# A change to a kernel

A Trainium2 kernel in raw Bass. Each change is traced through the code before it is run; then its result is given, and at the end why.

## The inputs

From the reference program:

~~~python
D_MODEL = 1024
BATCH = 1
SEQ = 512
DEPTH = 2
N_A = DEPTH // 2
N_B = DEPTH - N_A
HEAD_DIM = 64
MEM_LEN = 256
N_MEM_HEADS = 4
MEM_WIDTH = N_MEM_HEADS * HEAD_DIM
MIX_WIDTH = D_MODEL - MEM_WIDTH
CONV_CH = MIX_WIDTH
CONV_WIDTH = 31
N_FOX_HEADS = MIX_WIDTH // HEAD_DIM
D_FF = 2816
FFN_CONV_WIDTH = 3
BLOCK_Q = 128
RMS_EPS = 1e-6
LN_EPS = 1e-5
GRID_W = 64
CHUNK = 128
Q_BLOCK = 128
D_A = D_MODEL // 2
H_A = 8
HD_A = D_A // H_A
D_B = D_MODEL // 2
H_B = D_B // HEAD_DIM
KV_HEADS = 2
Q_PER_KV = H_B // KV_HEADS
D_KV = KV_HEADS * HEAD_DIM
ROPE_AXIS_DIM = HEAD_DIM // 2
ROPE_THETA = 10000.0
EPS = 1e-6
SPLITS = (D_A, D_A, D_A, D_B, D_KV, D_KV, D_B)
D_IN = sum(SPLITS)
D_MIX = D_A + D_B
_drawn_inputs = setup_inputs
def setup_inputs(seed=0):
    out = dict(first_inputs(seed))
    for name, value in second_inputs(seed + 1).items():
        if name != "x":
            out[name + "_2"] = value
    return out
def setup_inputs(seed=0):
    import zlib
    import numpy as np
    out = dict(_drawn_inputs(seed))
    spreads = {}
    factors = {'ln_b': 2.724, 'g_mem': 6.029, 'ln_a_b_2': 3.948, 'q_norm_g_2': 8.0, 'k_norm_g_2': 8.0}
    for name, (base, spread) in spreads.items():
        noise = np.random.default_rng([zlib.crc32(name.encode()), seed]).standard_normal(out[name].shape)
        drawn = base * np.exp(spread * noise) if base else spread * noise
        out[name] = __import__('jax').numpy.asarray(drawn.astype(out[name].dtype))
    for name, factor in factors.items():
        out[name] = (out[name] * factor).astype(out[name].dtype)
    return out
~~~

## The kernel

This version passes the check below. Parts that the changes do not touch are left out, as marked.

~~~python
from contextlib import ExitStack
import concourse.bass as bass
from concourse import mybir
P = 128
T = 512
TM = 256
D = 1024
KT = D // P
HD = 64
# ... lines 10 to 16 stand in the diff
FT = DFF // P
QT = T // P
UNIT = KT * P
SLOTS = 4
AHEAD = SLOTS - 1
# ... lines 22 to 33 left out
U_GLU = 0
U_QM0 = U_GLU + 2 * MT
U_MEM = U_QM0 + 2
U_OUT0 = U_MEM + 8
# ... lines 38 to 50 left out
    for first in (U_DN0, U_DN1):
# ... lines 52 to 54 left out
PARAMS = {}
def _place_params():
    at = 0
    for name, n in (("g_mix0", KT), ("g_mix1", KT), ("b_glu", 2 * MT), ("w_dw_a", MT * CW), ("b_dw_a", MT),
                    ("ln_g", MT), ("ln_b", MT), ("g_kv", KT), ("b_f", 1), ("g_mem", KT), ("g_ffn0", KT),
                    ("g_ffn1", KT), ("w_dw_f0", 2 * FT * 3), ("w_dw_f1", 2 * FT * 3), ("b_dw_f0", 2 * FT),
                    ("b_dw_f1", 2 * FT), ("g_final", KT), ("pre_g0", KT), ("pre_g1", KT), ("post_g0", KT),
                    ("post_g1", KT), ("lna_g0", AT), ("lna_g1", AT), ("lna_b0", AT), ("lna_b1", AT),
                    ("qn0", 1), ("qn1", 1), ("kn0", 1), ("kn1", 1)):
        PARAMS[name] = at
# ... lines 65 to 70 stand in the diff
    def did(self, ins):
        self.n += 1
        ins.then_inc(self.sem, 1)
        return ins
    def wait(self):
        self.engine.wait_ge(self.sem, self.at + self.n)
    def link(self, ins):
        self.did(ins)
        self.wait()
def two_blocks(nc, wstream, xT, memT, params, consts, rope, wsT, sbT, out):
    f32, f32r, bf16 = mybir.dt.float32, mybir.dt.float32r, mybir.dt.bfloat16
# ... lines 82 to 85 left out
    MUL, ADD, SUB = ALU.mult, ALU.add, ALU.subtract
    ctx = ExitStack()
    with ctx:
        start = (nc.sbuf_base + 31) // 32 * 32
        cursor = [start]
        def put(name, shape, dt, at=None):
            size = 4 if dt != bf16 else 2
            for n in shape[1:]:
                size *= n
            size = (size + 31) // 32 * 32
            where = cursor[0] if at is None else at
            if at is None:
                cursor[0] += size
            return nc.alloc_sbuf_tensor_at(name, shape, dt, offset=where)
        x = put("x", [P, KT, T], f32)
        xs_hi = put("xs_hi", [P, KT, T], f32r)
        xs_lo = put("xs_lo", [P, KT, T], f32r)
        raw = [put(f"raw{s}", [P, UNIT], f32) for s in range(SLOTS)]
# ... lines 104 to 115 left out
        rstd = put("rstd", [P, T], f32)
        sq_sum = put("sq_sum", [P, T], f32)
        mem_kv1 = put("mem_kv1", [P, 4, TM], f32)
        small = put("small", [P, 64], f32)
        small_m = put("small_m", [P, 64], f32)
        small_t = put("small_t", [P, 64], f32)
# ... lines 122 to 128 stand in the diff
        h0 = cursor[0]
        def region():
            at = [h0]
            def take(name, shape, dt=f32):
                n = 4
                for m in shape[1:]:
                    n *= m
                t = put(name, shape, dt, at[0])
# ... lines 137 to 147 stand in the diff
        hid_hi = take("hid_hi", [P, FT, T], f32r)
        hid_lo = take("hid_lo", [P, FT, T], f32r)
        take = region()
        memx = take("memx", [P, KT, TM])
        mem_hi = take("mem_hi", [P, KT, TM], f32r)
        mem_lo = take("mem_lo", [P, KT, TM], f32r)
        glu = take("glu", [P, MT, T + CW - 1])
        conv = take("conv", [P, MT, T])
# ... lines 156 to 168 stand in the diff
        kf = take("kf", [P, MT, T])
        vst = [take(f"vst{i}", [P, T]) for i in range(2)]
        vf = take("vf", [P, QT, MIX])
        qm1 = take("qm1", [P, 2, T])
        vm1 = take("vm1", [P, 2, TM])
        pt1 = [take(f"pt1_{i}", [P, QT, T]) for i in range(2)]
        fl = [take(f"fl{i}", [P, T]) for i in range(4)]
        take = region()
# ... lines 177 to 192 left out
        bank = [ctx.enter_context(nc.psum_tensor(f"bank{i}", [P, T], f32)) for i in range(8)]
        acc = bank[0:2]
        b_stat, b_cast = bank[2], bank[3]
        b_s = [bank[0], bank[1], bank[4], bank[5]]
# ... lines 197 to 207 stand in the diff
        unit_hi = sem("unit_hi")
        unit_lo = sem("unit_lo")
        unit_used = sem("unit_used")
        acc_free = sem("acc_free")
        consts_b = sem("consts_b")
        split_hi = sem("split_hi")
        split_lo = sem("split_lo")
        squared = sem("squared")
        sq_added = sem("sq_added")
# ... lines 217 to 220 left out
        x_new = sem("x_new")
        sum_up = sem("sum_up")
        dve_did = sem("dve_did")
# ... lines 224 to 234 stand in the diff
        s_act = sem("s_act")
        s_cent = sem("s_cent")
        vt_up = sem("vt_up")
# ... lines 238 to 288 left out
        (SP_A, SP_YA, SP_F0, SP_KV, SP_Q, SP_YF, SP_F1, SP_C0, SP_YC0, SP_C1, SP_YC1) = range(11)
# ... lines 290 to 314 left out
        STATS = ["x", "mem", "ln", "f0", "b", "f1", "fin", "pre0", "qk0", "ln0", "post0", "pre1", "qk1", "ln1", "post1"]
# ... lines 316 to 321 left out
        X_FIN, X_C0, X_C1 = range(3)
        VT_M0, VT_F, VT_M1, VT_C0, VT_C1, VT_END = 0, 2, 2 + MT, 4 + MT, 5 + MT, 6 + MT
        block = ctx.enter_context(nc.Block())
# ... lines 325 to 337 stand in the diff
                    sp.wait_ge(unit_lo, g * SLOTS + s - SLOTS + 1)
                    sp.dma_start(raw[s][:], wstream[g * SLOTS + s]).then_inc(unit_in[s], 16)
            for u in range(groups * SLOTS, UNITS):
                sp.wait_ge(unit_lo, u - SLOTS + 1)
                sp.dma_start(raw[u % SLOTS][:], wstream[u]).then_inc(unit_in[u % SLOTS], 16)
            for m in range(KT):
                sp.wait_ge(x_new, KT * X_C1 + m + 1)
                sp.dma_start(out[:, m, :], x[:, m, :]).then_inc(out_done, 16)
            sp.wait_ge(out_done, 16 * KT)
        @block.gpsimd
        def _(pool):
            def low(s, u):
                pool.wait_ge(unit_hi, u + 1)
                nc.gpsimd.tensor_tensor(w_lo[s][:].rearrange("p k c -> p (k c)"), raw[s][:],
                                        w_hi[s][:].rearrange("p k c -> p (k c)").bitcast(f32),
                                        SUB).then_inc(unit_lo, 1)
            def scale_probs(a):
                for i in range(a.n):
# ... lines 356 to 358 left out
                    nc.gpsimd.tensor_scalar(prob[b % 3][:, 0:nk], prob[b % 3][:, 0:nk], rinv[:, b % 4:b % 4 + 1],
                                            1.0, MUL, MUL).then_inc(at_p, 1)
            def lows(first, end):
                n = (end - first) // SLOTS
                if n >= 2:
                    with pool.Fori(0, n) as g:
                        for j in range(SLOTS):
                            low((first + j) % SLOTS, g * SLOTS + first + j)
# ... lines 367 to 373 stand in the diff
            scale_probs(att_m1)
            lows(U_OUT1 + AHEAD, U_IN2 + IN2_UNITS + AHEAD)
            scale_probs(att_g[0])
            lows(U_IN2 + IN2_UNITS + AHEAD, U_IN2 + L2_UNITS + IN2_UNITS + AHEAD)
            scale_probs(att_g[1])
            lows(U_IN2 + L2_UNITS + IN2_UNITS + AHEAD, UNITS)
        @block.scalar
        def _(act):
            A = nc.scalar.activation
            own = Tally(act_did, act)
            def high(u, g=0):
                s = u % SLOTS
                if u >= SLOTS:
                    act.wait_ge(unit_used, g * SLOTS + (u - SLOTS + 1))
                act.wait_ge(unit_in[s], g * 16 + (u // SLOTS + 1) * 16)
                A(w_hi[s][:].rearrange("p k c -> p (k c)"), raw[s][:], ACT.Copy).then_inc(unit_hi, 1)
            def high_for(step):
                u = step + AHEAD
                if u < UNITS:
                    high(u)
            def split(no, gain, source, ready=None):
                for k in range(KT):
# ... lines 396 to 398 left out
                    A(xs_hi[:, k, :], source(k), ACT.Copy, **kw).then_inc(split_hi, 1)
            def square(name, k, source):
# ... lines 401 to 403 left out
                A(sq[(base + k) % 2][:], source, ACT.Square).then_inc(squared, 1)
            def residual(first, name):
                for m in range(KT):
                    high_for(first + m)
                    act.wait_ge(acc_free, accs_before(first + m) + 1)
# ... lines 409 to 422 left out
            def out_high(a):
                def hook(p):
                    act.wait_ge(at_o, 2 * (a.p0 + p) + 2)
                    A(xs_hi[:, a.tile0 + p, :], b_o[(a.p0 + p) % 2][:], ACT.Copy).then_inc(split_hi, 1)
                return hook
            def values_down(no, dst, src_bank):
                act.wait_ge(vt_up, no + 1)
                A(dst, src_bank, ACT.Copy).then_inc(vt_down, 1)
            def ffn(l, up, dn, name):
                acc0 = accs_before(up)
                pairs0 = l * FT
                w0, b0 = PARAMS[f"w_dw_f{l}"], PARAMS[f"b_dw_f{l}"]
                with act.Fori(0, FT // 2) as g:
                    for j in range(2):
# ... lines 437 to 441 left out
                        for e, (src, dst) in enumerate(((u_g, t_g), (u_v, t_v))):
                            act.wait_ge(acc_free, g * 4 + (acc0 + 2 * j + e + 1))
# ... lines 444 to 446 left out
                            A(dst[:], src[:, 2:T + 2], ACT.Identity, scale=par[:, bass.ds(ch * 3 + (w0 + 2), 1)],
                              bias=par[:, bass.ds(ch + b0, 1)]).then_inc(tap0, 1)
                        act.wait_ge(taps, n * 2 + 1)
                        A(t_g[:], t_g[:], ACT.Silu).then_inc(silu_g, 1)
                        act.wait_ge(h_mul, n + 1)
                        A(hid_hi[:, pair, :], t_g[:], ACT.Copy).then_inc(h_hi, 1)
                for m in range(KT):
                    for c in range(DOWN_PER_TILE):
                        high_for(dn + m * DOWN_PER_TILE + c)
                    act.wait_ge(acc_free, accs_before(dn) + m + 1)
# ... lines 457 to 490 stand in the diff
                        act.wait_ge(sq_added, norm_at["mem"][1] + k - 1)
# ... lines 492 to 510 stand in the diff
                        square("ln", t, conv[:, t, :])
            for t in range(2):
                values_down(VT_M0 + t, vm0[:, :, t * P:(t + 1) * P],
                            b_vt[t][:, 0:TM].rearrange("p (k c) -> p k c", c=P))
            attend(att_m0, out_high(att_m0))
            for t in range(MT):
                act.wait_ge(s_norm, t + 1)
                own.link(A(conv[:, t, :], conv[:, t, :], ACT.Silu, scale=col("ln_g", t), bias=col("ln_b", t)))
                A(xs_hi[:, t, :], conv[:, t, :], ACT.Copy).then_inc(split_hi, 1)
            residual(U_OUT0, "f0")
# ... lines 521 to 529 left out
            act.wait_ge(unit_used, U_Q)
            split(SP_Q, "g_mix1", lambda k: x[:, k, :])
            F = slice(0, N_FOX)
            act.wait_ge(acc_free, accs_before(U_Q))
            A(fl[1][F, :], fl[0][F, :], ACT.Abs, bias=par[F, PARAMS["b_f"]:PARAMS["b_f"] + 1]).then_inc(f_act, 1)
            act.wait_ge(f_act, 1)
            A(fl[1][F, :], fl[1][F, :], ACT.Exp, scale=-1.0).then_inc(f_act, 1)
            act.wait_ge(f_act, 2)
            A(fl[1][F, :], fl[1][F, :], ACT.Ln, bias=1.0).then_inc(f_act, 1)
# ... lines 539 to 548 left out
            for l in range(2):
# ... lines 550 to 560 left out
                for j in range(IN2_UNITS):
                    high_for(u0 + j)
                    act.wait_ge(acc_free, a0 + j + 1)
                    if j < 5:
                        A(sq_qk[:, j, :], qk[:, j, :], ACT.Square).then_inc(q_sq, 1)
                        A(qk[:, j, :], qk[:, j, :], ACT.Copy,
                          scale=col(f"qn{l}" if j < 4 else f"kn{l}")).then_inc(q_gain, 1)
# ... lines 568 to 573 left out
                    if j == 15:
                        for t in range(AT):
                            act.wait_ge(s_norm, MT + AT * l + t + 1)
                            A(va[:, t, :], va[:, t, :], ACT.Identity, scale=col(f"lna_g{l}", t),
                              bias=col(f"lna_b{l}", t)).then_inc(s_act, 1)
# ... lines 579 to 600 left out
        def _(dve):
# ... lines 602 to 606 left out
            def scaled(dst, u, width=T, by=None, factor=None, bank=None):
                src = take_acc(u, accs_before(u))
                if bank is not None:
                    src = bank
                by = rstd if by is None else by
                p = dst.shape[0]
                if factor is None:
                    V.tensor_tensor(dst, src[0:p, 0:width], by[0:p, 0:width], MUL).then_inc(acc_free, 1)
                else:
                    V.scalar_tensor_tensor(out=dst, in0=src[0:p, 0:width], scalar=factor, in1=by[0:p, 0:width],
                                           op0=MUL, op1=MUL).then_inc(acc_free, 1)
# ... lines 618 to 655 left out
            def spread(name, dst, width=T):
                dve.wait_ge(cast_up, cast_no[name] + 1)
                V.tensor_copy(dst[:, 0:width], b_cast[:, 0:width]).then_inc(cast_down, 1)
                dve.wait_ge(cast_down, cast_no[name] + 1)
# ... lines 660 to 694 left out
            def out_low(a, no):
                def hook(p):
                    k = a.tile0 + p
                    nth = p if no == SP_YA else k
                    dve.wait_ge(split_hi, KT * no + nth + 1)
                    V.tensor_tensor(xs_lo[:, k, :], b_o[(a.p0 + p) % 2][:], xs_hi[:, k, :].bitcast(f32),
                                    SUB).then_inc(split_lo, 1)
                return hook
            def ffn(l, up, dn, name):
                acc0 = accs_before(up)
                pairs0 = l * FT
                w0 = PARAMS[f"w_dw_f{l}"]
# ... lines 707 to 709 left out
                with dve.Fori(0, FT // 2) as g:
                    for j in range(2):
                        pair = g * 2 + j
                        n = g * 2 + (pairs0 + j)
                        for e, dst in enumerate((u_g, u_v)):
                            dve.wait_ge(unit_used, g * 4 + (up + 2 * j + e + 1))
                            V.tensor_tensor(dst[:, 2:T + 2], acc[(acc0 + e) % 2][:], rstd[:], MUL).then_inc(acc_free, 1)
                        for e, (src, dst) in enumerate(((u_g, t_g), (u_v, t_v))):
                            ch = pair + e * FT
                            dve.wait_ge(tap0, n * 2 + (e + 1))
                            V.scalar_tensor_tensor(out=dst[:], in0=src[:, 1:1 + T],
                                                   scalar=par[:, bass.ds(ch * 3 + (w0 + 1), 1)], in1=dst[:],
                                                   op0=MUL, op1=ADD).then_inc(tap_mid, 1)
                            dve.wait_ge(tap_mid, n * 2 + (e + 1))
                            V.scalar_tensor_tensor(out=dst[:], in0=src[:, 0:T],
                                                   scalar=par[:, bass.ds(ch * 3 + w0, 1)], in1=dst[:],
                                                   op0=MUL, op1=ADD).then_inc(taps, 1)
                        dve.wait_ge(taps, n * 2 + 2)
                        dve.wait_ge(silu_g, n + 1)
                        V.tensor_tensor(t_g[:], t_g[:], t_v[:], MUL).then_inc(h_mul, 1)
                        dve.wait_ge(h_hi, n + 1)
                        V.tensor_tensor(hid_lo[:, pair, :], t_g[:], hid_hi[:, pair, :].bitcast(f32),
                                        SUB).then_inc(h_lo, 1)
                for m in range(KT):
                    dve.wait_ge(unit_used, dn + (m + 1) * DOWN_PER_TILE)
                    V.tensor_tensor(x[:, m, :], x[:, m, :], acc[(accs_before(dn) + m) % 2][:],
                                    ADD).then_inc(acc_free, 1)
                    add_square(name, m)
            def layer_norm(name, base, src, n):
                dve.wait_ge(sum_up, base[0] + 1)
                for t in range(n):
                    V.scalar_tensor_tensor(out=src[:, t, :], in0=b_vt[1][:], scalar=-1.0 / (n * P), in1=src[:, t, :],
                                           op0=MUL, op1=ADD).then_inc(s_cent, 1)
            def partial_sum(src, n, last):
                own.link(V.tensor_tensor(chan_sum[:], src[:, 0, :], src[:, 1, :], ADD))
                for t in range(2, n):
                    if t < n - 1:
# ... lines 747 to 779 stand in the diff
                elif t < MT - 1:
# ... lines 781 to 789 stand in the diff
                    for k in range(KT):
                        mem_low(k)
                dve.wait_ge(glu_ok, t + 1)
                for tap in range(DVE_TAPS):
                    c = chain[tap % 2][:]
                    window, weight = glu[:, t, tap:tap + T], col("w_dw_a", t * CW + tap)
                    if tap < 2:
                        own.did(V.tensor_scalar(c, window, weight, None, MUL))
# ... lines 798 to 803 stand in the diff
                    for k in range(KT):
                        base = norm_at["mem"][1]
                        dve.wait_ge(squared, base + k + 1)
                        if k == 0:
                            V.tensor_copy(sqm_sum[:], sqm[k % 2][:]).then_inc(sq_added, 1)
                        else:
                            dve.wait_ge(sq_added, base + k)
# ... lines 811 to 826 stand in the diff
                if t < MT:
                    V.tensor_tensor(conv[:, t, :], conv[:, t, :], rstd[:], MUL).then_inc(s_norm, 1)
                if t >= 2:
                    dve.wait_ge(split_hi, KT * SP_YA + t + 1)
                    V.tensor_tensor(xs_lo[:, t - 2, :], conv[:, t - 2, :], xs_hi[:, t - 2, :].bitcast(f32),
                                    SUB).then_inc(split_lo, 1)
            residual(U_OUT0, "f0")
            split(SP_F0, "g_ffn0", lambda k: x[:, k, :])
            invert("f0")
            spread("f0", rstd)
# ... lines 837 to 848 left out
            dve.wait_ge(acc_free, accs_before(U_Q))
# ... lines 850 to 855 left out
            V.tensor_tensor_scan(fl[3][F, :], fl[2][F, :], fl[0][F, :], 0.0, MUL, ADD).then_inc(f_done, 1)
# ... lines 857 to 886 left out
            for l in range(2):
# ... lines 888 to 892 left out
                for j in range(IN2_UNITS):
                    dst = (qk[:, j, :] if j < 5 else vch[:] if j == 5 else va[:, j - 6, :] if j < 10
# ... lines 895 to 940 left out
                def low(p):
                    dve.wait_ge(split_hi, KT * no + AT + p + 1)
                    V.tensor_tensor(xs_lo[:, AT + p, :], gb[:, p, :], xs_hi[:, AT + p, :].bitcast(f32),
                                    SUB).then_inc(split_lo, 1)
                def gated(p):
                    dve.wait_ge(at_o, 2 * (att_g[l].p0 + p) + 2)
                    dve.wait_ge(gb_silu, AT * l + p + 1)
                    V.tensor_tensor(gb[:, p, :], b_o[(att_g[l].p0 + p) % 2][:], gb[:, p, :], MUL).then_inc(yb_ok, 1)
# ... lines 949 to 952 left out
                for m in range(KT):
                    u = u0 + IN2_UNITS + m
                    src = take_acc(u, accs_before(u))
                    V.tensor_copy(o_sb(m), src[:]).then_inc(acc_free, 1)
                    add_square(f"post{l}", m)
                invert(f"post{l}")
                def post(k, by):
                    own.link(V.scalar_tensor_tensor(out=o_sb(k), in0=o_sb(k), scalar=col(f"post_g{l}", k), in1=by[:],
                                                    op0=MUL, op1=MUL))
                    V.tensor_tensor(x[:, k, :], x[:, k, :], o_sb(k), ADD).then_inc(x_new, 1)
                enter(l + 1, f"post{l}", post)
        @block.tensor
        def _(pe):
            MM = nc.tensor.matmul
            def products(dst, slot, k, hi, lo, start, stop):
                MM(dst, w_hi[slot][:, k, :], hi, start=start, stop=False)
                MM(dst, w_hi[slot][:, k, :], lo, start=False, stop=False)
                return MM(dst, w_lo[slot][:, k, :], hi, start=False, stop=stop)
            def unit(u, a, hi=xs_hi, lo=xs_lo, width=T, first=None, hook=None, g=0, first_sem=None, lead=0):
                slot = u % SLOTS
                pe.wait_ge(unit_lo, g * SLOTS + (u + 1))
                if a >= 2:
                    pe.wait_ge(acc_free, g * SLOTS + (a - 1))
                for k in range(KT):
# ... lines 977 to 984 stand in the diff
                    pe.wait_ge(unit_lo, u + e + 1)
                pe.wait_ge(acc_free, a)
                for k in range(KT):
                    pe.wait_ge(split_lo, first + k + 1)
                    for e in range(2):
                        last = products(acc[(a + e) % 2][:], (u + e) % SLOTS, k, xs_hi[:, k, :], xs_lo[:, k, :],
                                        k == 0, k == KT - 1)
                        if k == KT - 1:
                            last.then_inc(unit_used, 1)
                stat(name)
                pe.wait_ge(unit_lo, u + 3)
                for k in range(KT):
                    last = products(b_s[2][:], (u + 2) % SLOTS, k, xs_hi[:, k, :], xs_lo[:, k, :],
# ... lines 998 to 1000 left out
                last.then_inc(unit_used, 1)
            def stat(name, src=sq_sum, tiles=QT):
                _, base = norm_at[name]
                count = NORMS[norm_at[name][0]][1]
                pe.wait_ge(sq_added, base + count)
                n = stat_no[name]
                if n:
                    pe.wait_ge(stat_inv, n)
                for q in range(tiles):
                    last = MM(b_stat[:, q:q + 1], src[:, q * P:(q + 1) * P], ones[:, 0:1], start=True, stop=True)
                last.then_inc(stat_up, 1)
            def cast(name, tiles=QT):
                c = cast_no[name]
                pe.wait_ge(stat_inv, stat_no[name] + 1)
                if c:
                    pe.wait_ge(cast_down, c)
                for q in range(tiles):
                    last = MM(b_cast[:, q * P:(q + 1) * P], small[:, q:q + 1].to_broadcast([P, P]), ident,
                              start=True, stop=True)
                last.then_inc(cast_up, 1)
            def values_up(no, src, parts):
# ... lines 1022 to 1024 left out
                for q in range(parts):
                    last = nc.tensor.transpose(b[:, q * P:(q + 1) * P], src[:, q * P:(q + 1) * P], ident)
                last.then_inc(vt_up, 1)
            def attend(a):
                def scores(i):
# ... lines 1030 to 1034 left out
                    dst = b_s[b % 4][:, 0:nk]
                    last = MM(dst, a.q_of(h, qt), a.k_of(h, nk), start=True, stop=not a.causal)
                    if a.causal:
                        MM(dst, ident[0:N_FOX, h:h + 1].to_broadcast([N_FOX, P]), a.gates[0:N_FOX, 0:nk],
                           start=False, stop=False)
                        last = MM(b_s[b % 4][:, nk - P:nk], ident_b[:], mask_b[:], start=False, stop=True)
                    last.then_inc(at_s, 1)
                def transposes(i):
# ... lines 1043 to 1046 left out
                    for k in range(keys_of(a, i % QT) // P):
                        last = nc.tensor.transpose(b_t[b % 2][:, k * P:(k + 1) * P],
                                                   prob[b % 3][:, k * P:(k + 1) * P], ident)
                    last.then_inc(at_t, 1)
                def output(h):
# ... lines 1052 to 1059 left out
                    for k in range(nt):
                        q0 = k * P if a.causal else 0
                        last = MM(b_o[p % 2][half(h), q0:T], a.v_of(h, k), a.pt[h % 2][:, k, q0:T],
                                  start=(k == 0), stop=(k == nt - 1))
                    last.then_inc(at_o, 1)
# ... lines 1065 to 1071 left out
                        output(i // QT - 1)
                output(a.heads - 1)
            def ffn(l, up, dn, name, no):
                a0 = accs_before(up)
# ... lines 1076 to 1084 stand in the diff
                        unit(up + j, a0 + j, g=g)
                a0 = accs_before(dn)
                with pe.Fori(0, 2) as g:
                    for m in range(4):
                        pe.wait_ge(acc_free, g * 4 + (a0 + m - 1))
                        for c in range(DOWN_PER_TILE):
# ... lines 1091 to 1093 left out
                            pe.wait_ge(unit_lo, g * (4 * DOWN_PER_TILE) + (u + 1))
                            for k in range(KT):
                                t = c * KT + k
                                if t < FT:
# ... lines 1098 to 1132 stand in the diff
            pe.wait_ge(vt_down, VT_M0 + 2)
            pe.wait_ge(cast_down, cast_no["ln"] + 1)
            attend(att_m0)
            pe.wait_ge(at_exp, att_m0.i0 + att_m0.n)
            for m in range(KT):
                unit(U_OUT0 + m, accs_before(U_OUT0 + m), first=KT * SP_YA if m == 0 else None, lead=KT - MT)
# ... lines 1139 to 1145 stand in the diff
                    values_up(VT_F + t, vst[t % 2], QT)
            for j in range(KT):
                unit(U_Q + j, accs_before(U_Q + j), first=KT * SP_Q if j == 0 else None)
            pe.wait_ge(acc_free, accs_before(U_OUT1))
            pe.wait_ge(vt_down, VT_M1)
            for t in range(2):
                values_up(VT_M1 + t, mem_kv1[:, 2 + t, :], 2)
# ... lines 1153 to 1163 left out
            for l in range(2):
                u0 = U_IN2 + l * L2_UNITS
                a0 = accs_before(u0)
                for j in range(IN2_UNITS):
# ... lines 1168 to 1171 left out
                    if 6 <= j < 11:
# ... lines 1173 to 1176 left out
                        MM(b_s[2 + t % 2][:], rotm, qk[:, t, :], start=True, stop=True).then_inc(rot_up, 1)
                    if j == 7:
# ... lines 1179 to 1181 left out
                        for t in range(5):
                            for q in range(QT):
                                c = 2 * (t * QT + q)
                                last = MM(b_stat[:, c:c + 2], sq_qk[:, t, q * P:(q + 1) * P], headsel,
# ... lines 1186 to 1190 left out
                    if 9 <= j < 14:
# ... lines 1192 to 1194 left out
                        for q in range(QT):
                            for h in range(2):
                                c = 2 * (t * QT + q) + h
                                last = MM(b_cast[HD * h:HD * (h + 1), q * P:(q + 1) * P],
# ... lines 1199 to 1207 left out
                    if j in (16, 17):
                        pe.wait_ge(s_act, AT * (l + 1))
                        pe.wait_ge(vt_down, VT_C0 + l + 1)
                        for c in (2 * (j - 16), 2 * (j - 16) + 1):
# ... lines 1212 to 1214 left out
                            for t in range(AT):
                                last = nc.tensor.transpose(b_vt[c % 2][:, t * P:(t + 1) * P],
                                                           va[:, t, c * P:(c + 1) * P], ident)
                            last.then_inc(tok_up, 1)
                    if j >= 18:
# ... lines 1220 to 1225 left out
                        for c in range(QT):
                            for h in range(2):
                                last = MM(b_s[2 + t % 2][HD * h:HD * (h + 1), c * P:(c + 1) * P],
# ... lines 1229 to 1236 left out
                for m in range(KT):
                    unit(u0 + IN2_UNITS + m, a0 + IN2_UNITS + m,
                         first=KT * (SP_YC0, SP_YC1)[l] if m == 0 else None)
                stat(f"post{l}")
                cast(f"post{l}")
def _tiles(w):
    import numpy as np
    rows, cols = w.shape
# ... lines 1245 to 1274 left out
def _params(a):
    import numpy as np
    cols = np.zeros((P, N_PARAMS), np.float32)
    def put(name, v):
        v = np.asarray(v)
        if v.ndim == 1:
            v = v[:, None]
        n = v.shape[0] // P
        v = v.reshape(n, P, -1).transpose(1, 0, 2).reshape(P, -1)
        cols[:, PARAMS[name]:PARAMS[name] + v.shape[1]] = v
    for l in range(2):
# ... lines 1286 to 1294 left out
        put(f"kn{l}", np.tile(a["k_norm_g_2"][l], 2))
    put("b_glu", a["b_glu"][0])
    put("w_dw_a", a["w_dw_a"][0].T)
    put("b_dw_a", a["b_dw_a"][0])
# ... lines 1299 to 1301 left out
    put("g_mem", a["g_mem"])
    put("g_final", a["g_final"])
    put("b_f", np.concatenate([a["b_f"], np.zeros(P - N_FOX, np.float32)]))
# ... lines 1305 to 1311 stand in the diff
        if m % 32 < 16:
            c[m + 16, 2 * P + m] = -1.0
        else:
            c[m - 16, 2 * P + m] = 1.0
    q, k = np.arange(P)[:, None], np.arange(P)[None, :]
# ... lines 1317 to 1322 stand in the diff
    inv = np.float32(10000.0) ** (-np.arange(0, 32, 2, dtype=np.float32) / np.float32(32))
    t = np.arange(T)
    pos = [(t // 64).astype(np.float32), (t % 64).astype(np.float32)]
    ang = np.stack([pos[(p % HD) // 32] * inv[p % 16] for p in range(P)])
    return np.stack([np.cos(ang), np.sin(ang)], 1).astype(np.float32)
def kernel(**inputs):
    import numpy as np
    import concourse.bacc as bacc
    from concourse.bass_utils import run_bass_kernel_spmd
    a = {k: np.asarray(v) for k, v in inputs.items()}
# ... lines 1333 to 1350 left out
~~~

## The check

Each version is built for the chip and then run in the instruction-level simulator with its race detector on. The run must end, and the outputs must be finite and agree with the reference within bounds. A version can fail by a data race, a semaphore race, a deadlock, NaN or inf, wrong values, a read of memory that it has not written, or a refusal by the build. The simulator fills memory that was never written with NaN and refuses most reads of bytes that still belong to an earlier tile. The race detector takes semaphore waits and drains, with what follows from them, as order. Queue order serves between TensorE's matmuls and transposes, except in the row-tile case below; on another engine it does not order a compute instruction's write after an earlier compute instruction's read, whatever the distance. It also counts as data races, when nothing orders them, two engines on one PSUM bank and 32-partition quadrant, reads included; two matmuls from different row tiles of one tiling mode into one bank and quadrant; and two Pool instructions in which different Q7 cores both read or both write the same 16 partitions, the cores being counted from each operand's start partition. A wait on an engine's compute instruction covers its earlier compute instructions. Most reads of SBUF or PSUM bytes last written under another tensor's name are refused, padding included.

## Change 1, to the kernel above

~~~diff
--- before.py
+++ after.py
@@ -10,7 +10,9 @@
 MIX = 768
 MT = MIX // P
 CW = 31
-PE_TAPS = 8
+Q = 32
+NQ = P // Q
+PE_TAPS = 16
 DVE_TAPS = CW - PE_TAPS
 ROOT_BITS = float(0x5F3759DF)
 DFF = 2816
@@ -65,6 +67,7 @@
         at += n
     return at
 N_PARAMS = _place_params()
+N_CONSTS = 4 * P + 2 + Q
 class Tally:
     def __init__(self, sem, engine):
         self.sem, self.engine, self.n, self.at = sem, engine, 0, 0
@@ -122,7 +125,7 @@
         nmax = put("nmax", [P, 4], f32)
         rsum = put("rsum", [P, 4], f32)
         rinv = put("rinv", [P, 4], f32)
-        cst = put("cst", [P, 4 * P + 2], f32)
+        cst = put("cst", [P, N_CONSTS], f32)
         par = put("par", [P, N_PARAMS], f32)
         ident_b = put("ident_b", [P, P], bf16)
         mask_b = put("mask_b", [P, P], bf16)
@@ -137,11 +140,13 @@
                 at[0] += (n + 31) // 32 * 32
                 assert at[0] <= h0 + 2 * FT * T * 4
                 return t
+            take.at = lambda: at[0]
             return take
         assert h0 + 2 * FT * T * 4 <= nc.sbuf_usable_end, (h0 + 2 * FT * T * 4, nc.sbuf_usable_end)
         ident, ones, rotm = cst[:, 0:P], cst[:, P:2 * P], cst[:, 2 * P:3 * P]
         mask = cst[:, 3 * P:4 * P]
         headsel = cst[:, 4 * P:4 * P + 2]
+        fold = cst[:, 4 * P + 2:4 * P + 2 + Q]
         def col(name, k=0):
             return par[:, PARAMS[name] + k:PARAMS[name] + k + 1]
         take = region()
@@ -156,13 +161,14 @@
         qm0 = take("qm0", [P, 2, T])
         mem_kv0 = take("mem_kv0", [P, 4, TM])
         vm0 = take("vm0", [P, 2, TM])
+        pt0_at = take.at()
         pt0 = [take(f"pt0_{i}", [P, 2, T]) for i in range(2)]
+        part = [put(f"part{i}", [P, T], f32, pt0_at + i * T * 4) for i in range(NQ)]
         sqm = [take(f"sqm{i}", [P, TM]) for i in range(2)]
         sqm_sum = take("sqm_sum", [P, TM])
         rstd_m = take("rstd_m", [P, TM])
         gate = [take(f"gate{i}", [P, T]) for i in range(2)]
-        x_norm = [take(f"x_norm{i}", [P, T]) for i in range(2)]
-        diag = take("diag", [P, PE_TAPS, P])
+        diag = [take(f"diag{i}", [P, PE_TAPS, Q]) for i in range(2)]
         chain = [take(f"chain{i}", [P, T]) for i in range(2)]
         take = region()
         qf = take("qf", [P, MT, T])
@@ -197,11 +203,12 @@
         b_t = bank[6:8]
         b_o = bank[2:4]
         b_vt = [bank[6], bank[7]]
+        b_part, b_fold = bank[4:8], bank[3]
         def sem(name):
             return ctx.enter_context(nc.semaphore(name))
         consts_in = sem("consts_in")
         params_in = sem("params_in")
-        x_in = [sem("x_in0"), sem("x_in1")]
+        x_in = [sem(f"x_in{i}") for i in range(4)]
         mem_in = sem("mem_in")
         l2_in = sem("l2_in")
         unit_in = [sem(f"unit_in{s}") for s in range(SLOTS)]
@@ -224,11 +231,12 @@
         act_did = sem("act_did")
         memsplit_hi = sem("memsplit_hi")
         memsplit_lo = sem("memsplit_lo")
-        x_normed = sem("x_normed")
-        mem_normed = sem("mem_normed")
+        gate_ok = sem("gate_ok")
         glu_ok = sem("glu_ok")
         diag_ok = sem("diag_ok")
-        conv_up = sem("conv_up")
+        part_up = sem("part_up")
+        part_down = sem("part_down")
+        fold_up = sem("fold_up")
         conv_down = sem("conv_down")
         s_sum = sem("s_sum")
         s_norm = sem("s_norm")
@@ -325,13 +333,15 @@
         @block.sync
         def _(sp):
             sp.dma_start(par[:], params).then_inc(params_in, 16)
-            sp.dma_start(x[:, 0:4, :], xT[:, 0:4, :]).then_inc(x_in[0], 16)
-            sp.dma_start(x[:, 4:8, :], xT[:, 4:8, :]).then_inc(x_in[1], 16)
+            for i in range(4):
+                sp.dma_start(x[:, 2 * i:2 * i + 2, :], xT[:, 2 * i:2 * i + 2, :]).then_inc(x_in[i], 16)
+                if i == 0:
+                    sp.dma_start(raw[0][:], wstream[0]).then_inc(unit_in[0], 16)
+            sp.dma_start(raw[1][:], wstream[1]).then_inc(unit_in[1], 16)
             sp.dma_start(cst[:], consts).then_inc(consts_in, 16)
-            for u in range(SLOTS):
+            for u in range(2, SLOTS):
                 sp.dma_start(raw[u][:], wstream[u]).then_inc(unit_in[u], 16)
-                if u == 1:
-                    sp.dma_start(memx[:], memT).then_inc(mem_in, 16)
+            sp.dma_start(memx[:], memT).then_inc(mem_in, 16)
             groups = UNITS // SLOTS
             with sp.Fori(1, groups) as g:
                 for s in range(SLOTS):
@@ -367,7 +377,19 @@
                     first += n * SLOTS
                 for u in range(first, end):
                     low(u % SLOTS, u)
-            lows(0, U_OUT0 + AHEAD)
+            for t in range(MT):
+                low((2 * t) % SLOTS, 2 * t)
+                low((2 * t + 1) % SLOTS, 2 * t + 1)
+                if t == 0:
+                    pool.wait_ge(params_in, 16)
+                    pool.wait_ge(consts_in, 16)
+                if t >= 2:
+                    pool.wait_ge(part_up, NQ * (t - 1))
+                w0 = PARAMS["w_dw_a"] + t * CW + DVE_TAPS
+                nc.gpsimd.tensor_tensor(diag[t % 2][:], fold.unsqueeze(1).to_broadcast([P, PE_TAPS, Q]),
+                                        par[:, w0:w0 + PE_TAPS].unsqueeze(2).to_broadcast([P, PE_TAPS, Q]),
+                                        MUL).then_inc(diag_ok, 1)
+            lows(2 * MT, U_OUT0 + AHEAD)
             scale_probs(att_m0)
             lows(U_OUT0 + AHEAD, U_OUT1 + AHEAD)
             scale_probs(att_f)
@@ -457,34 +479,31 @@
                     square(name, m, x[:, m, :])
             act.wait_ge(params_in, 16)
             for k in range(KT):
-                if k % 4 == 0:
-                    act.wait_ge(x_in[k // 4], 16)
+                if k % 2 == 0:
+                    act.wait_ge(x_in[k // 2], 16)
+                A(xs_hi[:, k, :], x[:, k, :], ACT.Copy, scale=col("g_mix0", k)).then_inc(split_hi, 1)
                 square("x", k, x[:, k, :])
-            for u in range(AHEAD):
+                if k == 1:
+                    high(0)
+            for u in range(1, AHEAD):
                 high(u)
-            for k in range(KT):
-                act.wait_ge(x_normed, k + 1)
-                A(xs_hi[:, k, :], x_norm[k % 2][:], ACT.Copy).then_inc(split_hi, 1)
             act.wait_ge(consts_in, 16)
             A(ident_b[:], ident, ACT.Copy).then_inc(consts_b, 1)
             A(mask_b[:], mask, ACT.Copy).then_inc(consts_b, 1)
-            def conv_share(t):
-                act.wait_ge(conv_up, t + 1)
-                A(conv[:, t, :], b_s[2 + t % 2][:], ACT.Identity, bias=col("b_dw_a", t)).then_inc(conv_down, 1)
-            for t in range(MT):
+            def parts_down(t):
+                if t:
+                    act.wait_ge(fold_up, NQ * t)
+                for i in range(NQ):
+                    act.wait_ge(part_up, NQ * t + i + 1)
+                    A(part[i][:], b_part[i][:], ACT.Copy).then_inc(part_down, 1)
+            for t in range(MT + 1):
                 high_for(2 * t)
-                act.wait_ge(unit_used, 2 * t + 1)
-                A(glu[:, t, CW - 1:], acc[0][:], ACT.Identity, bias=col("b_glu", t)).then_inc(acc_free, 1)
                 if t:
-                    conv_share(t - 1)
-                for tap in range(PE_TAPS):
-                    ins = A(diag[:, tap, :], ident, ACT.Copy, scale=col("w_dw_a", t * CW + DVE_TAPS + tap))
-                ins.then_inc(diag_ok, 1)
+                    parts_down(t - 1)
                 high_for(2 * t + 1)
-                act.wait_ge(unit_used, 2 * t + 2)
-                if t >= 2:
-                    act.wait_ge(glu_ok, t - 1)
-                A(gate[t % 2][:], acc[1][:], ACT.Sigmoid, bias=col("b_glu", MT + t)).then_inc(acc_free, 1)
+                if t < MT:
+                    act.wait_ge(acc_free, 2 * t + 2)
+                    A(gate[t % 2][:], gate[t % 2][:], ACT.Sigmoid, bias=col("b_glu", MT + t)).then_inc(gate_ok, 1)
                 if t == 3:
                     act.wait_ge(mem_in, 16)
                     for k in range(KT):
@@ -492,19 +511,9 @@
                         A(sqm[k % 2][:], memx[:, k, :], ACT.Square).then_inc(squared, 1)
                 if t == 5:
                     for k in range(KT):
-                        act.wait_ge(mem_normed, k + 1)
-                        A(mem_hi[:, k, :], memx[:, k, :], ACT.Copy).then_inc(memsplit_hi, 1)
-            for j in range(2):
-                high_for(U_QM0 + j)
-                act.wait_ge(unit_used, U_QM0 + j + 1)
-                A(qm0[:, j, :], acc[j % 2][:], ACT.Copy, scale=HD ** -0.5).then_inc(acc_free, 1)
-                if j == 0:
-                    conv_share(MT - 1)
+                        A(mem_hi[:, k, :], memx[:, k, :], ACT.Copy, scale=col("g_mem", k)).then_inc(memsplit_hi, 1)
             for j in range(8):
                 high_for(U_MEM + j)
-                act.wait_ge(unit_used, U_MEM + j + 1)
-                dst = mem_kv0 if j < 4 else mem_kv1
-                A(dst[:, j % 4, :], acc[j % 2][:, 0:TM], ACT.Copy).then_inc(acc_free, 1)
                 if j == 4:
                     for t in range(MT):
                         act.wait_ge(s_cent, t + 1)
@@ -747,33 +756,27 @@
                         own.link(V.tensor_tensor(chan_sum[:], chan_sum[:], src[:, t, :], ADD))
                     else:
                         V.tensor_tensor(chan_sum[:], chan_sum[:], src[:, t, :], ADD).then_inc(s_sum, 1)
-            dve.wait_ge(params_in, 16)
-            dve.wait_ge(x_in[0], 16)
-            dve.wait_ge(x_in[1], 16)
             for t in range(MT):
                 own.did(V.memset(glu[:, t, 0:CW - 1], 0.0))
+            dve.wait_ge(params_in, 16)
             for k in range(KT):
+                dve.wait_ge(x_in[k // 2], 16)
+                dve.wait_ge(split_hi, KT * SP_A + k + 1)
+                V.scalar_tensor_tensor(out=xs_lo[:, k, :], in0=x[:, k, :], scalar=col("g_mix0", k),
+                                       in1=xs_hi[:, k, :].bitcast(f32), op0=MUL, op1=SUB).then_inc(split_lo, 1)
                 add_square("x", k)
             invert("x")
             spread("x", rstd)
-            for k in range(KT + 1):
-                if k < KT:
-                    if k >= 2:
-                        dve.wait_ge(split_lo, k - 1)
-                    V.scalar_tensor_tensor(out=x_norm[k % 2][:], in0=x[:, k, :], scalar=col("g_mix0", k), in1=rstd[:],
-                                           op0=MUL, op1=MUL).then_inc(x_normed, 1)
-                if k:
-                    dve.wait_ge(split_hi, k)
-                    V.tensor_tensor(xs_lo[:, k - 1, :], x_norm[(k - 1) % 2][:], xs_hi[:, k - 1, :].bitcast(f32),
-                                    SUB).then_inc(split_lo, 1)
             def mem_low(k):
                 dve.wait_ge(memsplit_hi, k + 1)
-                V.tensor_tensor(mem_lo[:, k, :], memx[:, k, :], mem_hi[:, k, :].bitcast(f32),
-                                SUB).then_inc(memsplit_lo, 1)
+                V.scalar_tensor_tensor(out=mem_lo[:, k, :], in0=memx[:, k, :], scalar=col("g_mem", k),
+                                       in1=mem_hi[:, k, :].bitcast(f32), op0=MUL, op1=SUB).then_inc(memsplit_lo, 1)
             def conv_finish(t):
                 own.wait()
+                dve.wait_ge(fold_up, NQ * (t + 1))
+                V.scalar_tensor_tensor(out=conv[:, t, :], in0=b_fold[:], scalar=col("b_dw_a", t), in1=chain[0][:],
+                                       op0=ADD, op1=ADD).then_inc(conv_down, 1)
                 dve.wait_ge(conv_down, t + 1)
-                own.link(V.tensor_tensor(conv[:, t, :], conv[:, t, :], chain[0][:], ADD))
                 own.link(V.tensor_tensor(conv[:, t, :], conv[:, t, :], chain[1][:], ADD))
                 if t == 0:
                     own.link(V.tensor_copy(chan_sum[:], conv[:, 0, :]))
@@ -781,9 +784,15 @@
                     own.link(V.tensor_tensor(chan_sum[:], chan_sum[:], conv[:, t, :], ADD))
                 else:
                     V.tensor_tensor(chan_sum[:], chan_sum[:], conv[:, t, :], ADD).then_inc(s_sum, 1)
+            def glu_half(t, e):
+                if t < MT:
+                    scaled(glu[:, t, CW - 1:] if e == 0 else gate[t % 2][:], 2 * t + e)
+                else:
+                    scaled(qm0[:, e, :], U_QM0 + e, factor=HD ** -0.5)
             def conv_tile(t):
-                dve.wait_ge(acc_free, 2 * t + 2)
-                V.tensor_tensor(glu[:, t, CW - 1:], glu[:, t, CW - 1:], gate[t % 2][:], MUL).then_inc(glu_ok, 1)
+                dve.wait_ge(gate_ok, t + 1)
+                V.scalar_tensor_tensor(out=glu[:, t, CW - 1:], in0=glu[:, t, CW - 1:], scalar=col("b_glu", t),
+                                       in1=gate[t % 2][:], op0=ADD, op1=MUL).then_inc(glu_ok, 1)
                 if t:
                     conv_finish(t - 1)
                 if t == MT - 1:
@@ -798,6 +807,12 @@
                     else:
                         dve.wait_ge(dve_did, own.n - 1)
                         own.did(V.scalar_tensor_tensor(out=c, in0=window, scalar=weight, in1=c, op0=MUL, op1=ADD))
+                    if tap == 5:
+                        glu_half(t + 1, 0)
+                    if tap == 12:
+                        glu_half(t + 1, 1)
+            glu_half(0, 0)
+            glu_half(0, 1)
             for t in range(MT):
                 conv_tile(t)
                 if t == 2:
@@ -811,16 +826,23 @@
                             V.tensor_tensor(sqm_sum[:], sqm_sum[:], sqm[k % 2][:], ADD).then_inc(sq_added, 1)
                 if t == 3:
                     invert("mem")
-                if t == 4:
-                    spread("mem", rstd_m, TM)
-                    for k in range(KT):
-                        V.scalar_tensor_tensor(out=memx[:, k, :], in0=memx[:, k, :], scalar=col("g_mem", k),
-                                               in1=rstd_m[:], op0=MUL, op1=MUL).then_inc(mem_normed, 1)
             conv_finish(MT - 1)
+            def mem_down(j):
+                dst = mem_kv0 if j < 4 else mem_kv1
+                scaled(dst[:, j % 4, :], U_MEM + j, TM, by=rstd_m)
+            spread("mem", rstd_m, TM)
+            mem_down(0)
+            mem_down(1)
             layer_norm("ln", (0,), conv, MT)
+            mem_down(2)
+            mem_down(3)
             for t in range(MT):
                 add_square("ln", t)
+            mem_down(4)
+            mem_down(5)
             invert("ln")
+            mem_down(6)
+            mem_down(7)
             spread("ln", rstd)
             attend(att_m0, out_low(att_m0, SP_YA))
             for t in range(MT + 2):
@@ -977,8 +999,8 @@
                     if first is not None:
                         pe.wait_ge(split_lo if first_sem is None else first_sem, first + min(k + lead, KT - 1) + 1)
                     last = products(acc[a % 2][:, 0:width], slot, k, hi[:, k, :], lo[:, k, :], k == 0, k == KT - 1)
-                    if k == 3 and hook is not None:
-                        hook()
+                    if hook is not None and k in hook:
+                        hook[k]()
                 last.then_inc(unit_used, 1)
             def enter_layer(u, a, first, name):
                 for e in range(2):
@@ -1076,9 +1098,9 @@
                 for j in range(4):
                     hook = None
                     if j == 0:
-                        hook = lambda: stat(name)
+                        hook = {3: lambda: stat(name)}
                     if j == 1:
-                        hook = lambda: cast(name)
+                        hook = {3: lambda: cast(name)}
                     unit(up + j, a0 + j, first=KT * no if j == 0 else None, hook=hook)
                 with pe.Fori(1, UP_UNITS // 4) as g:
                     for j in range(4):
@@ -1098,35 +1120,52 @@
                                     last = products(acc[(a0 + m) % 2][:], u % SLOTS, k, hid_hi[:, t, :],
                                                     hid_lo[:, t, :], t == 0, t == FT - 1)
                             last.then_inc(unit_used, 1)
+            def conv_parts(t):
+                pe.wait_ge(glu_ok, t + 1)
+                pe.wait_ge(diag_ok, t + 1)
+                if t:
+                    pe.wait_ge(part_down, NQ * t)
+                for g in range(PE_TAPS // NQ):
+                    for j in range(NQ):
+                        tap = g * NQ + j
+                        for i in range(NQ):
+                            rows = slice(Q * i, Q * (i + 1))
+                            last = MM(b_part[i][Q * j:Q * (j + 1), :], diag[t % 2][rows, tap, :],
+                                      glu[rows, t, DVE_TAPS + tap:DVE_TAPS + tap + T], start=g == 0,
+                                      stop=g == PE_TAPS // NQ - 1)
+                            if tap == PE_TAPS - 1:
+                                last.then_inc(part_up, 1)
+            def conv_fold(t):
+                pe.wait_ge(part_down, NQ * (t + 1))
+                if t:
+                    pe.wait_ge(conv_down, t)
+                for i in range(NQ):
+                    MM(b_fold[Q * i:Q * (i + 1), :], fold, part[i][:], start=True, stop=True).then_inc(fold_up, 1)
             pe.wait_ge(consts_in, 16)
-            stat("x")
-            cast("x")
             for j in range(2 * MT + 2):
-                unit(j, j, first=KT * SP_A if j == 0 else None)
+                unit(j, j, first=KT * SP_A if j == 0 else None,
+                     hook={3: lambda: stat("x")} if j == 1 else None)
+                if j == 1:
+                    cast("x")
                 if j >= 2 and j % 2 == 0:
-                    t = j // 2 - 1
-                    pe.wait_ge(glu_ok, t + 1)
-                    pe.wait_ge(diag_ok, t + 1)
-                    if t >= 2:
-                        pe.wait_ge(conv_down, t - 1)
-                    for tap in range(PE_TAPS):
-                        last = MM(b_s[2 + t % 2][:], diag[:, tap, :],
-                                  glu[:, t, DVE_TAPS + tap:DVE_TAPS + tap + T], start=tap == 0, stop=tap == PE_TAPS - 1)
-                    last.then_inc(conv_up, 1)
+                    conv_parts(j // 2 - 1)
+                if j >= 3 and j % 2:
+                    conv_fold((j - 3) // 2)
                 if j == 9:
                     stat("mem", sqm_sum, 2)
-                if j == 11:
-                    cast("mem", 2)
             for j in range(8):
                 unit(U_MEM + j, accs_before(U_MEM + j), mem_hi, mem_lo, TM, first=0 if j == 0 else None,
                      first_sem=memsplit_lo)
-                if j == 3:
+                if j == 0:
+                    pe.wait_ge(conv_down, MT)
+                    cast("mem", 2)
+                if j == 1:
                     pe.wait_ge(s_sum, 1)
                     MM(b_vt[1][:], ones, chan_sum[:], start=True, stop=True).then_inc(sum_up, 1)
-                if j == 7:
+                if j == 5:
                     stat("ln")
+            cast("ln")
             pe.wait_ge(acc_free, accs_before(U_OUT0))
-            cast("ln")
             pe.wait_ge(s_cent, MT)
             for t in range(2):
                 values_up(VT_M0 + t, mem_kv0[:, 2 + t, :], 2)
@@ -1139,7 +1178,7 @@
             ffn(0, U_UP0, U_DN0, "f0", SP_F0)
             for j in range(2 * MT + 1):
                 unit(U_KVF + j, accs_before(U_KVF + j), first=KT * SP_KV if j == 0 else None,
-                     hook=(lambda: stat("b")) if j == 0 else (lambda: cast("b")) if j == 1 else None)
+                     hook={3: lambda: stat("b")} if j == 0 else {3: lambda: cast("b")} if j == 1 else None)
                 if j > MT:
                     t = j - 1 - MT
                     pe.wait_ge(acc_free, accs_before(U_KVF + MT + t) + 1)
@@ -1305,7 +1344,7 @@
     return cols
 def _consts():
     import numpy as np
-    c = np.zeros((P, 4 * P + 2), np.float32)
+    c = np.zeros((P, N_CONSTS), np.float32)
     c[:, 0:P] = np.eye(P)
     c[:, P:2 * P] = 1.0
     for m in range(P):
@@ -1317,6 +1356,7 @@
     c[:, 3 * P:4 * P] = np.where(k > q, np.float32(NEG), np.float32(0.0))
     c[0:HD, 4 * P] = 1.0
     c[HD:P, 4 * P + 1] = 1.0
+    c[:, 4 * P + 2:] = np.tile(np.eye(Q), (NQ, 1))
     return c
 def _rope():
     import numpy as np
~~~

### Trace

1. Hunks in order.
   - Constants: `PE_TAPS` 8 to 16, so `DVE_TAPS` is 15; `Q`=32, `NQ`=4; `N_CONSTS`=546.
   - SBUF: `cst` widens and gains `fold`; `take.at` is added; `part[0..3]` lies over `pt0`; `x_norm` goes; `diag` becomes two [P,16,32] tiles.
   - PSUM: `b_part` = banks 4 to 7, `b_fold` = bank 3 (also `b_cast`).
   - Semaphores: four `x_in`; `gate_ok`, `part_up`, `part_down`, `fold_up` are new; `x_normed`, `mem_normed`, `conv_up` go.
   - SP: the loads are reordered.
   - Pool: builds `diag`.
   - ACT: splits raw x times gain, copies parts down, no longer drains `acc`.
   - DVE: `xs_lo`, `glu_half`, the new `conv_finish`, `mem_down`.
   - PE: `hook` becomes a dict; `conv_parts` and `conv_fold`; stat and cast move.
   - `_consts` fills `fold`.

2. Space. `diag` was 8·128·4 = 4096 bytes and is 2·16·32·4 = 4096. `x_norm` frees 4096. `cst` grows from 2080 to 2208 padded bytes. Growth before `h0` is 128 bytes; the total cannot be formed because allocations are left out. `pt0` holds 2·2·512·4 = 8192 bytes, exactly four `part` tiles of 2048.

3. Convolution arithmetic. `diag[p,tap,c]` = (p%32==c)·w[p,15+tap]. For row block i, tap = 4g+j goes to bank 4+i, quadrant j, with `start=g == 0` and `stop` at g=3. `fold` (K=128, M=32) then sums the four quadrants into rows 32i to 32i+31 of bank 3. Taps 0 to 14 on DVE and 15 to 30 on PE make 31. `w0 = PARAMS["w_dw_a"] + t * CW + DVE_TAPS` agrees, and the window `DVE_TAPS + tap` ends at 30+512 = 542, the width of `glu`.

4. Do different row tiles meet in one bank and quadrant? Bank 4+i receives only rows 32i, so no. Does a start clear a neighbour's partial sum? The PSUM page of the Trainium skill says `first_mm` clears the bank only in the quadrants written; each (i,j) group owns its quadrant. The groups survive. The TensorE page allows 32-by-32 tile positions at 0/32/64/96, taken from operand and output start partitions, and these match.

5. `part_up`. At tap 15 the four matmuls increment for i=0..3. ACT waits `NQ * t + i + 1` and reads bank 4+i. Could a later row tile's increment arrive first? The TensorE page says matmuls start and end strictly in program order, so value i+1 comes from the matmul of row block i. Whether the detector is as generous over increments from separate row tiles is the residual doubt. The next `conv_parts(t)` waits `part_down` ≥ 4t, so no bank is rewritten before it is copied.

6. `part` and `b_fold`. `parts_down(t)` waits `fold_up` ≥ 4t before rewriting `part`; `conv_fold(t)` waits `part_down` ≥ 4(t+1) and `conv_down` ≥ t. Tile 0: is bank 3 free after `cast("x")`? Its parts need `glu_ok` 1, which DVE issues after `spread("x")` has waited `cast_down`. Closed. Last: `cast("mem", 2)` waits `conv_down` ≥ 6, and `cast("ln")` follows the old `cast_down` guard. Bank 7's sum matmul comes after PE waited `part_down` 24.

7. `diag`. Pool waits `params_in` and `consts_in`, and at t≥2 `part_up` ≥ 4(t-1): t=2 waits 4, the end of `conv_parts(0)`, the last reader of `diag[0]`; t=5 waits 16. PE waits `diag_ok` ≥ t+1. All operands start at partition 0, so Q7 cores keep their own rows. No PSUM operand occurs.

8. Deadlock at the start. ACT fills `xs_hi` for k=0..7 beside squares; DVE follows `split_hi`, adds, and then inverts. PE runs unit 0, and in unit 1 after k=3 `stat("x")`, then `cast("x")`. Units 0 and 1 need no `acc_free`. DVE drains both: `acc_free`=2; ACT's sigmoid waits 2; `gate_ok`=1; `glu_ok`=1. PE unit 2 needs `unit_lo` 3 and `acc_free` 1. `high(4)` waits `unit_used` 1; `high(5)` waits 2.

9. Middle, t=3. DVE after tile 2 takes the memory squares, which ACT makes after its fourth gate; that gate needs `acc_free` 8 from `glu_half(3,1)` inside tile 2, and parts of tile 2 from PE j=6. Pool has by then lowered units 6 and 7, held only by `part_up` 8 from j=4. `invert("mem")` after tile 3 needs `stat` at j=9; there `conv_fold(3)` needs ACT's t=4 `parts_down(3)` and `conv_down` 3, both earlier. No cycle.

10. End. At tile 5, `glu_half(6, ·)` drains units 12 and 13 into `qm0`: `acc_free` 14. ACT's last trip copies tile 5's parts, PE j=13 folds, `conv_down`=6. PE's unit `U_MEM` (a=14) needs `acc_free` 13 and `memsplit_lo`, made before tile 5's taps. Then `cast("mem")`, `mem_down(0)`, `(1)`: `acc_free` 16. ACT's `high_for(U_MEM+4)` waits units to `U_MEM+3`, and that one needs `acc_free` 16. It is met before `layer_norm` is awaited. Squares follow; unit 5 then `stat("ln")`; units 6 and 7 need 19 and 20, given by `mem_down(4)` and `(5)`. Closed.

11. Reuse on DVE. `spread("ln", rstd)` rewrites `rstd` after `cast_up`; PE's unit at a=15 had waited `acc_free` 14, covering every `rstd` reader. `gate[(t+1)%2]` is rewritten after tile t's `wait_ge(glu_ok, t + 1)`, which covers the previous reader. `chain[0]` is read by the instruction that raises `conv_down`, which is waited; `chain[1]`'s reader is linked. The `glu` memsets are covered by the `glu_ok` wait.

12. Values. `scaled` multiplies by `rstd` after the product, so leaving x unnormalised is equivalent; `qm0` has its factor, `mem_kv` uses `rstd_m`. `b_glu` is added after scaling for both halves, and `b_dw_a` enters in `conv_finish` once. `memx` is no longer overwritten, and `mem_hi`/`mem_lo` split memx·g_mem.

13. First reads. `cst` arrives whole by DMA, `fold` included; `_consts` fills its 32 columns. The lines that size the DRAM constants are left out. `pt0` is used only by `attend(att_m0)`, far behind the final `fold_up`, and its writers there precede its reads. One `x_in` per pair of tiles, `wait_ge(x_in[k // 2], 16)`, guards both readers.

14. Weighing. No printed line yields a race or a cycle. The riskiest access is the row-tiled matmul output in banks 4 to 7 read by ACT; one bank per row block, with `act.wait_ge(part_up, NQ * t + i + 1)`, closes it. The forecast is a pass, with some doubt over the row-tile increments and the unseen builder checks.

Verdict before the run: it passes the check (chance of passing: 73 in 100).

### Result

The version passed the check.

## Why change 1 passed

A near version failed with a data race:

~~~text
RaceCondition: Single-core race (core 0)
READ(cst_82) without proper synchronization with prior op WRITE(cst_82) that updates consts_in to 16, but this READ only waited on consts_in >= 0. The prior op is SDMA packets on HWDGE queue of SP (qSPDynamicHW) engines 0,1,2,3,4,5,6,7,8,9,10,11,12,13,14,15 (#7 on engine 0).
Prior Instruction I-151 :  SP DMACopy out=[dt.float32@cst_82_set:[[546, 128], [1, 546]]] in=[dt.float32@consts_set:[[546, 128], [1, 546]]] queue=qSPDynamicHW mode=Copy oob_is_err=True cce_op=AluOpType.bypass single_packet=False ant_dge_precooked=True  update:S[consts_in]+=16
[cut]
~~~

From that version to this one:

~~~diff
--- before.py
+++ after.py
@@ -1142,4 +1142,5 @@
                 for i in range(NQ):
                     MM(b_fold[Q * i:Q * (i + 1), :], fold, part[i][:], start=True, stop=True).then_inc(fold_up, 1)
+            pe.wait_ge(consts_in, 16)
             for j in range(2 * MT + 2):
                 unit(j, j, first=KT * SP_A if j == 0 else None,
~~~

The weak place is PE's first read of `cst`. The change puts the `cst` load after `raw[0]`, the x tiles and `raw[1]`, and moves `stat("x")`, which reads `ones[:, 0:1]`, into unit 1's hook at k=3. The line `pe.wait_ge(consts_in, 16)` ahead of `for j in range(2 * MT + 2):` keeps that read behind the DMA.

The near version lacks only that line. Its message reports a READ of `cst_82` that waited only on `consts_in >= 0`, against the write by I-151. The reading instruction is cut off; by the code it is likely a matmul of `stat("x")`.

No other printed wait stands in. Unit 1 needs `unit_lo` 2, and Pool lowers units 0 and 1 before its own `pool.wait_ge(consts_in, 16)`. `stat` waits `sq_added`, fed by ACT squares made before `act.wait_ge(consts_in, 16)`, and `split_lo` comes from x and the gains. Waits on Pool and ACT therefore do not reach PE in time.

The rule is in the message, and the DMA page agrees: the data has landed only at the full increment of 16.

On a chip. No chip run of this version is shown, and a pass in the simulator leaves that open.

The trace in hindsight. The forecast was right, but no step closed the risk the near run exposes. Step 13 says "`cst` arrives whole by DMA, `fold` included" and never cites PE's `consts_in` wait; step 7 covers Pool's only. Step 14 names banks 4 to 7 as riskiest instead.

Step 9 is false in "held only by `part_up` 8 from j=4": Pool lowers units 6 and 7 before the t=3 wait, so the last `part_up` wait ahead of them is t=2's, for 4, from `conv_parts(0)` at j=2. Its no-cycle finding stands.

The run settles, for the checker, step 5's doubt over row-tile increments and step 2's unformed space total. Step 13's claim about `pt0` writers and step 10's count with `accs_before` rest on left-out lines.

To carry over. When a change delays a constants load and moves its first reader, check that each reading engine has its own completed wait on that load, or an ordered path from one, before its first read.
